# A change to a kernel

A Trainium2 kernel in raw Bass. Each change is traced through the code before it is run; then its result is given, and at the end why.

## The inputs

From the reference program:

~~~python
D_MODEL = 1024
BATCH = 1
SEQ = 1024
DEPTH = 1
GDN_HEADS = 8
GDN_HEAD_DIM = 128
GDN_WIDTH = GDN_HEADS * GDN_HEAD_DIM
SHORT_CONV = 4
CHUNK = 64
CONF_CH = D_MODEL
CONF_KERNEL = 31
N_EXPERTS = 64
TOP_K = 8
N_GROUPS = 8
TOPK_GROUPS = 4
EXPERT_FF = 256
SHARED_FF = 256
ROUTED_SCALE = 2.5
EXPERT_BLOCK = 128
DEEPNORM_ALPHA = (2 * DEPTH) ** 0.25
DEEPNORM_BETA = (8 * DEPTH) ** -0.25
EPS = 1e-6
N_IN = 4 * GDN_WIDTH + 2 * GDN_HEADS + 2 * CONF_CH + 2 * D_MODEL
kernel_name = "hybrid_gdn_conformer_moe_deepnorm"
_drawn_inputs = setup_inputs
def setup_inputs(seed: int = 0) -> dict:
    key = jax.random.key(seed)
    ks = jax.random.split(key, 26)
    L, D = DEPTH, D_MODEL
    f32 = jnp.float32
    def nrm(k, shape, scale):
        return jax.random.normal(k, shape, f32) * scale
    dt = jnp.exp(jax.random.uniform(ks[4], (L, GDN_HEADS), f32, jnp.log(1e-3), jnp.log(1e-1)))
    return {
        "x": nrm(ks[0], (BATCH, SEQ, D), 1.0),
        "w_in": nrm(ks[1], (L, D, N_IN), D ** -0.5),
        "conv_qkv": nrm(ks[2], (L, SHORT_CONV, 3 * GDN_WIDTH), SHORT_CONV ** -0.5),
        "a_log": jnp.log(jax.random.uniform(ks[3], (L, GDN_HEADS), f32, 1.0, 16.0)),
        "dt_bias": dt + jnp.log(-jnp.expm1(-dt)),
        "o_norm_g": 1.0 + nrm(ks[5], (L, GDN_HEAD_DIM), 0.02),
        "w_oa": nrm(ks[6], (L, GDN_WIDTH, D), GDN_WIDTH ** -0.5 * DEEPNORM_BETA),
        "dw_w": nrm(ks[7], (L, CONF_KERNEL, CONF_CH), CONF_KERNEL ** -0.5),
        "dw_b": nrm(ks[8], (L, CONF_CH), 0.02),
        "cln_g": 1.0 + nrm(ks[9], (L, CONF_CH), 0.02),
        "cln_b": nrm(ks[10], (L, CONF_CH), 0.02),
        "w_ob": nrm(ks[11], (L, CONF_CH, D), CONF_CH ** -0.5 * DEEPNORM_BETA),
        "w_o": nrm(ks[12], (L, D, D), D ** -0.5 * DEEPNORM_BETA),
        "ln1_g": 1.0 + nrm(ks[13], (L, D), 0.02),
        "ln1_b": nrm(ks[14], (L, D), 0.02),
        "w_router": nrm(ks[15], (L, D, N_EXPERTS), D ** -0.5),
        "router_bias": nrm(ks[16], (L, N_EXPERTS), 0.01),
        "w_gate_e": nrm(ks[17], (L, N_EXPERTS, D, EXPERT_FF), D ** -0.5),
        "w_up_e": nrm(ks[18], (L, N_EXPERTS, D, EXPERT_FF), D ** -0.5),
        "w_down_e": nrm(ks[19], (L, N_EXPERTS, EXPERT_FF, D), EXPERT_FF ** -0.5 * DEEPNORM_BETA),
        "w_sh_gate": nrm(ks[20], (L, D, SHARED_FF), D ** -0.5),
        "w_sh_up": nrm(ks[21], (L, D, SHARED_FF), D ** -0.5),
        "w_sh_down": nrm(ks[22], (L, SHARED_FF, D), SHARED_FF ** -0.5 * DEEPNORM_BETA),
        "ln2_g": 1.0 + nrm(ks[23], (L, D), 0.02),
        "ln2_b": nrm(ks[24], (L, D), 0.02),
    }
def setup_inputs(seed=0):
    import zlib
    import numpy as np
    out = dict(_drawn_inputs(seed))
    spreads = {}
    factors = {'o_norm_g': 4.456,
     'dw_b': 3.043,
     'cln_g': 4.027,
     'cln_b': 5.512,
     'ln2_g': 2.907,
     'ln2_b': 2.848}
    for name, (base, spread) in spreads.items():
        noise = np.random.default_rng([zlib.crc32(name.encode()), seed]).standard_normal(out[name].shape)
        drawn = base * np.exp(spread * noise) if base else spread * noise
        out[name] = __import__('jax').numpy.asarray(drawn.astype(out[name].dtype))
    for name, factor in factors.items():
        out[name] = (out[name] * factor).astype(out[name].dtype)
    return out
~~~

## The kernel

This version passes the check below. Parts that the changes do not touch are left out, as marked.

~~~python
from contextlib import ExitStack
import concourse.bass as bass
from concourse import mybir
F32 = mybir.dt.float32
F32R = mybir.dt.float32r
I32 = mybir.dt.int32
U32 = mybir.dt.uint32
ALU = mybir.AluOpType
ACT = mybir.ActivationFunctionType
AX = mybir.AxisListType
P = 128
S = 1024
D = 1024
KT = D // P
NT = S // P
HALF = 512
# ... lines 17 to 20 left out
TAPS_S, TAPS_L = 4, 31
E = 64
FF = 256
NGRP = 8
TOPK = 8
# ... lines 26 to 32 left out
MAXB = S * TOPK // P + E
# ... lines 34 to 38 left out
    nc.tensor.matmul(out, w_hi, x_hi, start=first, stop=False)
    nc.tensor.matmul(out, w_hi, x_lo, start=False, stop=False)
    return nc.tensor.matmul(out, w_lo, x_hi, start=False, stop=last)
def alone(eng, passed):
    eng.sem_inc(passed, 1)
class Kernel:
# ... lines 45 to 47 left out
    def sems(self, ctx, *names):
        out = [self.nc.alloc_semaphore(n) for n in names]
        self.stage_sems += out
        return out[0] if len(out) == 1 else out
# ... lines 52 to 56 left out
    def sb(self, ctx, name, shape, dt=F32):
        return ctx.enter_context(self.nc.sbuf_tensor(name, shape, dt))
    def ring(self, ctx, tag):
        r = {}
        r["raw"] = [self.sb(ctx, f"{tag}_raw{j}", [P, KT, P]) for j in range(2)]
        r["hi"] = [self.sb(ctx, f"{tag}_hi{j}", [P, KT, P], F32R) for j in range(2)]
        r["lo"] = [self.sb(ctx, f"{tag}_lo{j}", [P, KT, P], F32R) for j in range(2)]
        r["loaded"] = [self.sems(ctx, f"{tag}_loaded{j}") for j in range(2)]
# ... lines 65 to 76 left out
        self.nc.vector.tensor_tensor(r["lo"][j][:], r["raw"][j][:], r["hi"][j][:].bitcast(F32),
                                     ALU.subtract).then_inc(r["w_ready"], 1)
# ... lines 79 to 81 left out
        nc, ctx, a = self.nc, self.ctx, self.a
        self.passed = nc.alloc_semaphore("passed")
        sb = self.sb
# ... lines 85 to 115 left out
    def load_x(self):
        nc, a = self.nc, self.a
        with ExitStack() as ctx:
# ... lines 119 to 146 left out
            def _(sp):
# ... lines 148 to 158 left out
                    sp.dma_start(r["raw"][j][:], self.w_in_tile(3 * D + j * P)).then_inc(r["loaded"][j], 16)
# ... lines 160 to 172 left out
            def _(pool):
# ... lines 174 to 182 left out
                link(g.affine_select(out=self.ident[:], in_=self.ident[:], compare_op=ALU.not_equal, fill=1.0,
                                     base=0, pattern=[[-1, P]], channel_multiplier=1))
# ... lines 185 to 187 left out
                link(g.affine_select(out=self.last_row[:], in_=self.last_row[:], compare_op=ALU.is_ge, fill=0.0,
                                     base=-(P - 1), pattern=[[0, P]], channel_multiplier=1))
                link(g.memset(self.tri_excl[:], 1.0))
                link(g.affine_select(out=self.tri_excl[:], in_=self.tri_excl[:], compare_op=ALU.is_gt, fill=0.0,
                                     base=0, pattern=[[1, P]], channel_multiplier=-1))
                link(g.memset(self.neg_mask[:], 0.0))
                link(g.affine_select(out=self.neg_mask[:], in_=self.neg_mask[:], compare_op=ALU.is_ge, fill=NEG,
                                     base=0, pattern=[[1, P]], channel_multiplier=-1))
# ... lines 196 to 206 left out
            def _(pe):
# ... lines 208 to 248 left out
            def _(act):
# ... lines 250 to 272 left out
            def _(dve):
                v = nc.vector
                for i in range(NT):
                    dve.wait_ge(hi_done, i + 1)
                    sl = self.x_lo[:, :, i * P:(i + 1) * P].rearrange("p (b k) t -> p b k t", b=2)
                    hi = self.x_hi[:, :, i * P:(i + 1) * P].rearrange("p (b k) t -> p b k t", b=2).bitcast(F32)
# ... lines 279 to 285 left out
                    v.tensor_tensor(r["lo"][j][:], r["raw"][j][:], r["hi"][j][:].bitcast(F32), ALU.subtract
                                    ).then_inc(r["w_ready"], 1)
# ... lines 288 to 323 left out
    def project(self, r, out, j, x_hi, x_lo, steps=range(KT), halves=(0, 1)):
# ... lines 325 to 332 left out
    def delta_net(self):
        nc, sb, a = self.nc, self.sb, self.a
        PAD = TAPS_S - 1
        with ExitStack() as ctx:
# ... lines 337 to 346 left out
            sg = [nxt[:, 0, j, :] for j in range(2)]
# ... lines 348 to 411 left out
            def _(sp):
# ... lines 413 to 422 left out
                    sp.dma_start(r["raw"][n % 2][:], self.w_in_tile(col)).then_inc(r["loaded"][n % 2], 16)
# ... lines 424 to 497 left out
            def _(pe):
# ... lines 499 to 623 left out
            def _(act):
                A = nc.scalar.activation
                def hi(n):
                    j = n % 2
                    act.wait_ge(r["loaded"][j], n // 2 * 16 + 16)
                    if n >= 2:
                        act.wait_ge(pj_done, n - 1)
                    A(r["hi"][j][:], r["raw"][j][:], ACT.Copy).then_inc(r["hi_ready"], 1)
# ... lines 632 to 770 left out
            def _(dve):
                v = nc.vector
                tt, stt = v.tensor_tensor, v.scalar_tensor_tensor
                def lo(n):
                    j = n % 2
                    dve.wait_ge(r["hi_ready"], n + 1)
                    tt(r["lo"][j][:], r["raw"][j][:], r["hi"][j][:].bitcast(F32), ALU.subtract).then_inc(r["w_ready"], 1)
                def conv(G, p, j, part=range(TAPS_S)):
                    if p == 0:
                        return
                    base = conv_no(G, p, j) * 2 * TAPS_S
# ... lines 782 to 787 left out
                    for t in part:
                        w = self.par[:, bass.ds(G * GH + j, 1), R_SC + t * 3 + KIND[p]]
                        for hf in range(2):
                            acc = nxt[:, KIND[p], j, hf * HALF:(hf + 1) * HALF]
                            src = rp[j][:, hf * HALF + t:hf * HALF + t + HALF]
# ... lines 793 to 943 left out
            def _(pool):
# ... lines 945 to 990 left out
    def branches(self):
        nc, sb, a = self.nc, self.sb, self.a
        with ExitStack() as ctx:
# ... lines 994 to 1002 left out
            ht = [sb(ctx, f"br_h{b}", [P, HALF]) for b in range(2)]
# ... lines 1004 to 1007 left out
            o_in = [self.sems(ctx, f"o_in_sem{i}") for i in range(2)]
            uc_in = [self.sems(ctx, f"uc_in{t}") for t in range(2)]
            gt_in = [self.sems(ctx, f"br_gate_in{i}") for i in range(NGB)]
            h_stored = [self.sems(ctx, f"h_stored{b}") for b in range(2)]
            (o_hi, o_lo, mean_done, centred, sqd, var_done, sqrt_done, rstd_done, normed, activated, u_hi, u_lo,
             mm_done, ps_read, h_ready) = self.sems(
# ... lines 1014 to 1021 left out
            def _(sp):
                def tile(n):
# ... lines 1024 to 1027 left out
                    sp.dma_start(r["raw"][n % 2][:], w).then_inc(r["loaded"][n % 2], 16)
# ... lines 1029 to 1038 left out
                def h_store(n):
                    t, br, c = tile_at(n)
                    sp.wait_ge(h_ready, t * KT + c + 1)
                    sp.dma_start(self.h_d[c * P:(c + 1) * P, hs[t]], ht[c % 2][:]).then_inc(h_stored[c % 2], 16)
# ... lines 1043 to 1063 left out
            def _(pe):
# ... lines 1065 to 1095 left out
            def _(act):
                A = nc.scalar.activation
                def hi(n):
                    act.wait_ge(r["loaded"][n % 2], n // 2 * 16 + 16)
                    if n >= 2:
                        act.wait_ge(mm_done, n - 1)
                    A(r["hi"][n % 2][:], r["raw"][n % 2][:], ACT.Copy).then_inc(r["hi_ready"], 1)
                def o_split(t, ks):
                    for k in ks:
# ... lines 1105 to 1107 left out
                        A(src_hi[0][:, k, :], oh[:, k, :], ACT.Copy).then_inc(o_hi, 1)
                def u_split(t, ks):
                    for k in ks:
# ... lines 1111 to 1113 left out
                        A(src_hi[1][:, k, :], uc[:, k, hs[t]], ACT.Copy).then_inc(u_hi, 1)
# ... lines 1115 to 1128 left out
                first, second, every = range(4), range(4, KT), range(KT)
# ... lines 1130 to 1166 left out
            def _(dve):
                v = nc.vector
                tt = v.tensor_tensor
                def lo(n):
                    dve.wait_ge(r["hi_ready"], n + 1)
                    tt(r["lo"][n % 2][:], r["raw"][n % 2][:], r["hi"][n % 2][:].bitcast(F32), ALU.subtract
                       ).then_inc(r["w_ready"], 1)
# ... lines 1174 to 1197 left out
                def gated(n):
# ... lines 1199 to 1207 left out
                    tt(ht[c % 2][:], ps[n % 4][:], gt[n % NGB][:], ALU.mult).then_inc(ps_read, 1)
                    dve.wait_ge(ps_read, n + 1)
                    tt(ht[c % 2][:], ht[c % 2][:], ha[:, c, :], ALU.add).then_inc(h_ready, 1)
                first, second, every = range(4), range(4, KT), range(KT)
# ... lines 1212 to 1243 left out
    def norm_stats(self, dve, y, stats, mv, sem, base, met=None):
# ... lines 1245 to 1247 left out
        dve.wait_ge(sem, base + 2)
# ... lines 1249 to 1251 left out
    def mix_norm(self):
        nc, sb, a = self.nc, self.sb, self.a
        with ExitStack() as ctx:
            wraw = [sb(ctx, f"wo_raw{j}", [P, 2, D]) for j in range(3)]
            wh = sb(ctx, "wo_hi", [P, KT, D], F32R)
            wl = sb(ctx, "wo_lo", [P, KT, D], F32R)
            hraw = [sb(ctx, f"h_raw{j}", [P, KT, P]) for j in range(2)]
            hh = [sb(ctx, f"h_hi{j}", [P, KT, P], F32R) for j in range(2)]
# ... lines 1260 to 1268 left out
            PARTS = KT // 2
            parts = [slice(i * KT // PARTS, (i + 1) * KT // PARTS) for i in range(PARTS)]
            w_in = [self.sems(ctx, f"wo_in{i}") for i in range(PARTS)]
            h_in = [self.sems(ctx, f"h_in{j}") for j in range(2)]
            xr_in = [self.sems(ctx, f"xres_in{j}") for j in range(2)]
            x1_out = [self.sems(ctx, f"x1_out{j}") for j in range(2)]
            (w_hi, w_lo, h_hi, h_lo, par_in, mm_done, res, st, sq, rstd, nrm, x1_ready, tr_done, th, tl) = \
                self.sems(ctx, "wo_hi_s", "wo_lo_s", "h_hi_s", "h_lo_s", "ln1_par", "mix_mm", "ln1_res", "ln1_st",
# ... lines 1277 to 1279 left out
            def _(sp):
# ... lines 1281 to 1283 left out
                def x_tile(i, j):
                    sp.dma_start(y[j][:], a["x"][0, bass.ds(i * P, P), :]).then_inc(xr_in[j], 16)
                w_o = a["w_o"][0].rearrange("(k p) n -> p k n", p=P)
                h_tile(0, 0)
                for i, ks in enumerate(parts):
# ... lines 1289 to 1293 left out
                    sp.dma_start(wraw[i % 3][:], w_o[:, ks, :]).then_inc(w_in[i], 16)
# ... lines 1295 to 1304 left out
            def _(pool):
                with pool.Fori(0, NT // 2) as i2:
                    for j in range(2):
# ... lines 1308 to 1311 left out
                        pool.dma_start(self.x1_d[bass.ds(i * P, P), :], y[j][:]).then_inc(x1_out[j], 16)
# ... lines 1313 to 1315 left out
            def _(pe):
                def transposes(i, j):
                    pe.wait_ge(x1_ready, i + 1)
                    for k in range(KT):
                        last = nc.tensor.transpose(tp[j][:, k // 4, k % 4, :], y[j][:, k * P:(k + 1) * P], self.ident[:])
                    last.then_inc(tr_done, 1)
# ... lines 1322 to 1342 left out
            def _(act):
                A = nc.scalar.activation
                def h_split(n, i2, j, wait):
# ... lines 1346 to 1348 left out
                    A(hh[j][:], hraw[j][:], ACT.Copy).then_inc(h_hi, 1)
                def tile(i, j, more):
# ... lines 1351 to 1355 left out
                    A(self.x1_hi[:, :, bass.ds(i * P, P)].rearrange("p (b k) t -> p b k t", b=2), tp[j][:],
                      ACT.Copy).then_inc(th, 1)
                h_split(0, 0, 0, False)
                for i, ks in enumerate(parts):
                    act.wait_ge(w_in[i], 16)
                    A(wh[:, ks, :], wraw[i % 3][:], ACT.Copy).then_inc(w_hi, 1)
# ... lines 1362 to 1368 left out
            def _(dve):
                v = nc.vector
                def h_split(n, j):
                    dve.wait_ge(h_hi, n + 1)
                    v.tensor_tensor(hl[j][:], hraw[j][:], hh[j][:].bitcast(F32), ALU.subtract).then_inc(h_lo, 1)
                def finish(i, j):
                    dve.wait_ge(th, i + 1)
                    for b in range(2):
                        last = v.tensor_tensor(self.x1_lo[:, 4 * b:4 * b + 4, bass.ds(i * P, P)], tp[j][:, b],
                                               self.x1_hi[:, 4 * b:4 * b + 4, bass.ds(i * P, P)].bitcast(F32),
                                               ALU.subtract)
                    last.then_inc(tl, 1)
                def tile(i, j, i2, more):
# ... lines 1382 to 1391 left out
                    v.tensor_scalar(y[j][:], y[j][:], mv[:, 0:1], rs[:], ALU.subtract, ALU.mult).then_inc(rstd, 1)
# ... lines 1393 to 1400 left out
                for i, ks in enumerate(parts):
                    dve.wait_ge(w_hi, i + 1)
                    v.tensor_tensor(wl[:, ks, :], wraw[i % 3][:], wh[:, ks, :].bitcast(F32), ALU.subtract
# ... lines 1404 to 1406 left out
                with dve.Fori(0, NT // 2 - 1) as i2:
# ... lines 1408 to 1411 left out
    def shared_and_route(self):
        nc, sb, a = self.nc, self.sb, self.a
        with ExitStack() as ctx:
# ... lines 1415 to 1420 left out
            hid = sb(ctx, "sh_hid", [P, 2, S])
# ... lines 1422 to 1446 left out
            nb = sb(ctx, "n_blocks", [P, E])
# ... lines 1448 to 1455 left out
            w_in = [self.sems(ctx, f"sh_in{j}") for j in range(2)]
            y_in = [self.sems(ctx, f"shx_in{j}") for j in range(2)]
            (wr_in, b_in, wd_in, wr_hi, wr_lo, wr_z, r_mm, r_sig, r_tr, dv, pos_done, cnt_done, fill_in, w_hi, w_lo, mm_s,
             act_s, hid_s, hh_s, hl_s, wdh_s, wdl_s, mm_d, y_add, y_out, pool_c, scat, sl_ready, cut) = self.sems(
# ... lines 1460 to 1463 left out
            self.sel_done = self.sems(ctx, "sel_done")
# ... lines 1465 to 1468 left out
            def _(sp):
# ... lines 1470 to 1472 left out
                for m in range(4):
# ... lines 1474 to 1476 left out
                    sp.dma_start(wsr[m % 2][:], w.rearrange("(k p) n -> p k n", p=P)).then_inc(w_in[m % 2], 16)
# ... lines 1478 to 1490 left out
            def _(pe):
# ... lines 1492 to 1503 left out
                def up(m):
                    pe.wait_ge(w_lo, m + 1)
                    if m >= 2:
                        pe.wait_ge(hid_s, m // 2)
# ... lines 1508 to 1527 left out
                pe.wait_ge(hl_s, 2)
# ... lines 1529 to 1538 left out
            def _(act):
                A = nc.scalar.activation
                act.wait_ge(wr_in, 16)
                A(wrh[:], wrr[:], ACT.Copy).then_inc(wr_hi, 1)
                def hi(m):
                    act.wait_ge(w_in[m % 2], (m // 2 + 1) * 16)
                    if m >= 2:
                        act.wait_ge(mm_s, m - 1)
                    A(wsh[m % 2][:], wsr[m % 2][:], ACT.Copy).then_inc(w_hi, 1)
                hi(0)
                hi(1)
                act.wait_ge(r_mm, 1)
                A(sT[:], fl(rps[0:E]), ACT.Sigmoid).then_inc(r_sig, 1)
                for c in range(2):
                    act.wait_ge(mm_s, 2 * c + 1)
                    A(hid[:, c, :], fl(ps[0][:]), ACT.Silu).then_inc(act_s, 1)
                    if c == 0:
                        hi(2)
                        hi(3)
                    act.wait_ge(hid_s, c + 1)
                    A(hidh[:, c, :], hid[:, c, :], ACT.Copy).then_inc(hh_s, 1)
                act.wait_ge(wd_in, 16)
                A(wdh[:], wdr[:], ACT.Copy).then_inc(wdh_s, 1)
            @block.vector
            def _(dve):
# ... lines 1564 to 1570 left out
                def lo(m):
                    dve.wait_ge(w_hi, m + 1)
                    tt(wsl[m % 2][:], wsr[m % 2][:], wsh[m % 2][:].bitcast(F32), ALU.subtract).then_inc(w_lo, 1)
                def hidden(c):
                    dve.wait_ge(mm_s, 2 * c + 2)
                    dve.wait_ge(act_s, c + 1)
                    tt(hid[:, c, :], hid[:, c, :], fl(ps[1][:]), ALU.mult).then_inc(hid_s, 1)
                    dve.wait_ge(hh_s, c + 1)
                    tt(hidl[:, c, :], hid[:, c, :], hidh[:, c, :].bitcast(F32), ALU.subtract).then_inc(hl_s, 1)
                v.memset(wrr[:], 0.0).then_inc(wr_z, 1)
                dve.wait_ge(wr_hi, 1)
                tt(wrl[:], wrr[:], wrh[:].bitcast(F32), ALU.subtract).then_inc(wr_lo, 1)
                lo(0)
                lo(1)
# ... lines 1585 to 1600 left out
                for t in range(NT):
                    sl = slice(t * NGRP, (t + 1) * NGRP)
# ... lines 1603 to 1613 left out
                step(v.tensor_scalar(grk[:], grk[:], 1.0, BIG, ALU.subtract, ALU.mult))
# ... lines 1615 to 1628 left out
                lo(2)
                lo(3)
# ... lines 1631 to 1643 left out
                v.tensor_scalar(si8[:], fl(s8[:]), 1.0, None, ALU.subtract).then_inc(sl_ready, 1)
# ... lines 1645 to 1649 left out
                step(v.tensor_reduce(nb[:], cge[:], AX.X, ALU.add))
                step(v.memset(one_r[:], 1.0))
                step(v.tensor_tensor_scan(nbc[:], one_r[:], nb[:], 0.0, ALU.mult, ALU.add))
                step(tt(nbc[:], nbc[:], nb[:], ALU.subtract))
                step(v.tensor_copy(self.plan[:, :, 0:1], nb[0:1, :].unsqueeze(2)))
                step(v.tensor_copy(self.plan[:, :, 1:2], nbc[0:1, :].unsqueeze(2)))
                hidden(1)
                dve.wait_ge(wdh_s, 1)
                tt(wdl[:], wdr[:], wdh[:].bitcast(F32), ALU.subtract).then_inc(wdl_s, 1)
# ... lines 1659 to 1664 left out
            def _(pool):
# ... lines 1666 to 1668 left out
                g.affine_select(out=lt[:], in_=lt[:], compare_op=ALU.is_gt, fill=0.0, base=0,
                                pattern=[[1, NGRP], [-1, NGRP]], channel_multiplier=0).then_inc(pool_c, 1)
                g.iota(ebase[:], pattern=[[S, E]], base=1, channel_multiplier=0,
                       allow_small_or_imprecise_dtypes=True).then_inc(pool_c, 1)
                g.iota(thr[:], pattern=[[P, NT]], base=0, channel_multiplier=0,
# ... lines 1674 to 1676 left out
                g.iota(pair[:, :, 0:1].rearrange("p (t k) o -> p t (k o)", k=8), pattern=[[P, NT], [0, 8]], base=0,
                       channel_multiplier=1, allow_small_or_imprecise_dtypes=True).then_inc(pool_c, 1)
                g.iota(pair[:, :, 2:3].rearrange("p (t k) o -> p t (k o)", k=8), pattern=[[P * TOPK, NT], [1, TOPK]],
                       base=0, channel_multiplier=TOPK, allow_small_or_imprecise_dtypes=True).then_inc(pool_c, 1)
                pool.wait_ge(pool_c, 7)
                pool.wait_ge(sl_ready, 1)
                for i in range(NT * 8):
                    pool.indirect_dma_start(self.slot_d, bass.IndirectOffsetOnAxis(si8[:, i:i + 1], 0),
                                            pair[:, i, :], None).then_inc(scat, 16)
                pool.wait_ge(scat, NT * 8 * 16)
    def block_tables(self):
        nc, sb = self.nc, self.sb
        Q = E * NT // P
        with ExitStack() as ctx:
            rows = sb(ctx, "slot_rows", [P, Q, P, 3])
            ps = ctx.enter_context(nc.psum_tensor("tab_ps", [P, 3, Q, P], F32))
            r_in, tr_done, tab = self.sems(ctx, "rows_in", "tab_tr", "tab_done")
# ... lines 1694 to 1696 left out
            def _(sp):
# ... lines 1698 to 1700 left out
            def _(dve):
# ... lines 1702 to 1705 left out
                for i, dst in enumerate((self.tok_tab, self.wt_tab, self.row_tab)):
                    dve.wait_ge(tr_done, i + 1)
                    v.tensor_copy(dst[:], ps[:, i].rearrange("p q s -> p (q s)"))
            @block.tensor
            def _(pe):
                for i in range(3):
                    pe.wait_ge(tab, i + 1)
                    for q in range(Q):
                        last = nc.tensor.transpose(ps[:, i, q, :], cols[i][:, q, :], self.ident[:])
                    last.then_inc(tr_done, 1)
# ... lines 1716 to 1726 stand in the diff
            dl = [sb(ctx, f"ed_lo{j}", [P, 2, D], F32R) for j in range(BUFS)]
            xl_d = sb(ctx, "x_landing", [P, D])
            xg = sb(ctx, "x_gather", [P, D])
            xh = sb(ctx, "xg_hi", [P, KT, P], F32R)
            xl = sb(ctx, "xg_lo", [P, KT, P], F32R)
            sg = sb(ctx, "gate_act", [P, FF])
            hid = sb(ctx, "hidden", [P, FF])
            hh = sb(ctx, "hid_hi", [P, 2, P], F32R)
            hl = sb(ctx, "hid_lo", [P, 2, P], F32R)
            yb = sb(ctx, "y_block", [P, D])
            idx_g, idx_s = (sb(ctx, n, [P, 1], U32) for n in ("idx_gather", "idx_scatter"))
            late_rows = sb(ctx, "late_rows", [P, MAXB + NT + LAG], U32)
            gu = ctx.enter_context(nc.psum_tensor("gu_ps", [P, 2, FF], F32))
# ... lines 1740 to 1788 stand in the diff
                def gather(n, column):
                    alone(pool, self.passed)
                    g.tensor_copy(idx_g[:], self.tok_tab[:, column]).then_inc(idx_c, 1)
                    g.tensor_copy(late_rows[:, bass.ds(n + LAG, 1)], self.row_tab[:, column]).then_inc(idx_l, 1)
                    pool.wait_ge(idx_c, n + 1)
                    alone(pool, self.passed)
                    pool.indirect_dma_start(xl_d[:], None, self.x1_d, bass.IndirectOffsetOnAxis(idx_g[:, 0:1], 0),
                                            bounds_check=S - 1, oob_is_err=False).then_inc(xg_in, 16)
                def hand_over(n):
                    pool.wait_ge(xg_in, n * 16 + 16)
                    pool.wait_ge(t_done, n * 2 + 2)
# ... lines 1800 to 1802 left out
                def scatter(n):
# ... lines 1804 to 1806 left out
                    g.tensor_copy(idx_s[:], late_rows[:, bass.ds(n, 1)]).then_inc(idx_t, 1)
                    pool.wait_ge(idx_t, n + 1)
                    pool.wait_ge(y_ready, n + 1)
                    alone(pool, self.passed)
                    pool.indirect_dma_start(self.yr_d, bass.IndirectOffsetOnAxis(idx_s[:, 0:1], 0), yb[:], None,
                                            bounds_check=S * TOPK - 1, oob_is_err=False).then_inc(scat, 16)
                g.memset(xl_d[:], 0.0).then_inc(init, 1)
                g.memset(yb[:], 0.0).then_inc(y_ready, LAG)
                g.memset(late_rows[:, 0:LAG], int(NONE)).then_inc(init, 1)
                pool.sem_inc(t_done, 2)
                pool.dma_start(self.credit_d[0], self.ong[:]).then_inc(scat, 16)
# ... lines 1818 to 1831 stand in the diff
                        pool.wait_ge(t_done, total * 2 + 2)
                        pool.sem_inc(x_here, 1)
                pool.wait_ge(scat, (total + LAG) * 16 + 16)
            @block.tensor
            def _(pe):
                def transposes(gb):
                    pe.wait_ge(x_here, gb + 1)
                    xv = xg[:].rearrange("p (c k) -> p k c", k=KT)
                    for k in range(KT):
                        last = nc.tensor.transpose(xt[:, k // 4, k % 4, :], xv[:, k, :], self.ident[:])
                        if k % 4 == 3:
                            last.then_inc(t_done, 1)
                def gate_up(j, ks):
                    for k in ks:
# ... lines 1846 to 1852 stand in the diff
                        for hf in range(2):
                            last = split3(nc, yp[:, hf, :], hh[:, h, :], hl[:, h, :],
                                          dh[j][:, h, hf * HALF:(hf + 1) * HALF],
# ... lines 1856 to 1933 stand in the diff
                v = nc.vector
# ... lines 1935 to 1972 stand in the diff
        ON_PE = 5
        with ExitStack() as ctx:
            y = [sb(ctx, f"y2_{i}", [P, D]) for i in range(NT)]
            rows = [sb(ctx, f"y_rows{s}", [P, TOPK, D]) for s in range(SETS)]
            g_b = sb(ctx, "ln2_g_b", [P, D])
            b_b = sb(ctx, "ln2_b_b", [P, D])
            stats = [sb(ctx, f"ln2_stats{i}", [P, 2, 6]) for i in range(NT)]
# ... lines 1980 to 1982 left out
            y_in = [self.sems(ctx, f"y2_in{i}") for i in range(NT)]
            dve_rows = [self.sems(ctx, f"y2_rows_dve{s}") for s in range(SETS)]
            pe_rows = [self.sems(ctx, f"y2_rows_pe{s}") for s in range(SETS)]
            par_in, added, pe_sum, st, sq, rc, nrm, fin, out = self.sems(
# ... lines 1987 to 1990 left out
            def _(sp):
                token_rows = self.yr_d.rearrange("(t r) d -> t r d", r=TOPK)
                def rows_in(i):
# ... lines 1994 to 1996 left out
                    for part, arrived in ((slice(0, TOPK - ON_PE), dve_rows), (slice(TOPK - ON_PE, TOPK), pe_rows)):
# ... lines 1998 to 2012 left out
            def _(pe):
# ... lines 2014 to 2024 left out
            def _(act):
# ... lines 2026 to 2029 left out
            def _(dve):
# ... lines 2031 to 2035 left out
                for i in range(NT + 1):
# ... lines 2037 to 2045 left out
                    if i >= 1:
# ... lines 2047 to 2051 left out
                        v.tensor_scalar(y[n][:], y[n][:], mv[n][:, 0:1], rs[n][:], ALU.subtract, ALU.mult).then_inc(nrm, 1)
# ... lines 2053 to 2057 left out
_INS = ["x", "w_in", "conv_qkv", "a_log", "dt_bias", "o_norm_g", "w_oa", "dw_w", "dw_b", "cln_g", "cln_b",
        "w_ob", "w_o", "ln1_g", "ln1_b", "w_router", "router_bias", "w_gate_e", "w_up_e", "w_down_e",
        "w_sh_gate", "w_sh_up", "w_sh_down", "ln2_g", "ln2_b"]
def decoder_layer(nc, *aps, upto=99):
    a = dict(zip(_INS + ["out"], aps))
    ctx = ExitStack()
    with ctx:
        k = Kernel(nc, a)
        k.ctx = ctx
        k.constants()
        with ExitStack() as xctx:
            k.x_hi = k.sb(xctx, "x_hi", [P, KT, S], F32R)
            k.x_lo = k.sb(xctx, "x_lo", [P, KT, S], F32R)
# ... lines 2071 to 2084 left out
        k.plan = k.sb(ctx, "plan", [1, E, 2], I32)
        with ExitStack() as tctx:
# ... lines 2087 to 2099 left out
            k.wt_tab = k.sb(tctx, "wt_tab", [P, E * NT])
# ... lines 2101 to 2104 left out
            k.experts()
# ... lines 2106 to 2122 left out
~~~

## The check

Each version is built for the chip and then run in the instruction-level simulator with its race detector on. The run must end, and the outputs must be finite and agree with the reference within bounds. A version can fail by a data race, a semaphore race, a deadlock, NaN or inf, wrong values, a read of memory that it has not written, or a refusal by the build. The simulator fills memory that was never written with NaN and refuses most reads of bytes that still belong to an earlier tile.

## Change 1, to the kernel above

~~~diff
--- before.py
+++ after.py
@@ -1716,11 +1716,10 @@
     def experts(self):
         nc, sb, a = self.nc, self.sb, self.a
         with ExitStack() as ctx:
-            PIECES = 6
+            GU = 2
             BUFS = 3
-            SLOTS = 6
             LAG = 4
-            raw = [sb(ctx, f"e_raw{q}", [P, 4 * FF]) for q in range(SLOTS)]
+            raw = [sb(ctx, f"e_raw{i}", [P, 2, 4 * FF]) for i in range(GU + 1)]
             wh = [sb(ctx, f"e_hi{j}", [P, KT, 2, FF], F32R) for j in range(BUFS)]
             wl = [sb(ctx, f"e_lo{j}", [P, KT, 2, FF], F32R) for j in range(BUFS)]
             dh = [sb(ctx, f"ed_hi{j}", [P, 2, D], F32R) for j in range(BUFS)]
@@ -1740,49 +1739,56 @@
             xt = ctx.enter_context(nc.psum_tensor("xg_ps", [P, 2, 4, P], F32))
             ht = ctx.enter_context(nc.psum_tensor("ht_ps", [P, 2, P], F32))
             yp = ctx.enter_context(nc.psum_tensor("y_ps", [P, 2, HALF], F32))
-            w_in = [self.sems(ctx, f"e_in{q}") for q in range(SLOTS)]
-            (hi_s, lo_s, xg_in, t_done, xh_s, xl_s, gu_done, sg_s, hid_s, ht_done, hh_s, hl_s, y_done, y_ready,
+            w_in = [self.sems(ctx, f"e_in{i}") for i in range(GU + 1)]
+            (hi_s, lo_s, dhi_s, dlo_s, xg_in, t_done, xh_s, xl_s, gu_done, sg_s, hid_s, ht_done, hh_s, hl_s, y_done, y_ready,
              x_here, idx_c, idx_t, idx_l, scat, init) = self.sems(
-                ctx, "e_hi_s", "e_lo_s", "xg_in", "xg_tr", "xg_hi_s", "xg_lo_s", "gu_done", "sg_s",
+                ctx, "e_hi_s", "e_lo_s", "ed_hi_s", "ed_lo_s", "xg_in", "xg_tr", "xg_hi_s", "xg_lo_s", "gu_done", "sg_s",
                 "hid_s", "ht_done", "hh_s", "hl_s", "yb_done", "yb_ready", "x_here", "idx_moved", "idx_s_s", "idx_late", "y_scat", "e_init")
             block = ctx.enter_context(nc.Block())
             fl = lambda x: x.rearrange("p a b -> p (a b)")
             def piece(j, i):
-                if i < 4:
-                    ks, w = slice(4 * (i // 2), 4 * (i // 2) + 4), i % 2
-                    return raw[i][:].rearrange("p (k f) -> p k f", k=4), wh[j][:, ks, w, :], wl[j][:, ks, w, :]
-                return raw[i][:], dh[j][:, i - 4, :], dl[j][:, i - 4, :]
-            def plan(eng, e):
-                row = self.plan[0:1, bass.ds(e, 1), :]
-                nb = eng.value_load(row[:, :, 0:1].rearrange("p a b -> p (a b)"), min_val=1, max_val=NT)
-                base = eng.value_load(row[:, :, 1:2].rearrange("p a b -> p (a b)"), min_val=0, max_val=MAXB - 1)
-                return nb, base
-            def all_experts(eng, expert):
-                for e in range(BUFS):
-                    expert(e, e, 0, True)
+                if i < GU:
+                    wkf = lambda w: w[j][:, 4 * i:4 * i + 4, :, :].rearrange("p k w f -> p w k f")
+                    return raw[i][:].rearrange("p w (k f) -> p w k f", k=4), wkf(wh), wkf(wl)
+                return raw[i][:], dh[j][:], dl[j][:]
+            def first_block(eng, e):
+                return eng.value_load(self.plan[0:1, bass.ds(e, 1), 1:2].rearrange("p a b -> p (a b)"),
+                                      min_val=0, max_val=MAXB - 1)
+            def blocks(eng, e):
+                return eng.value_load(self.plan[0:1, bass.ds(e, 1), 0:1].rearrange("p a b -> p (a b)"),
+                                      min_val=1, max_val=NT)
+            def all_experts(eng, run):
+                run([(e, e, 0) for e in range(BUFS)])
                 with eng.Fori(1, E // BUFS - 1) as e3:
-                    for j in range(BUFS):
-                        expert(e3 * BUFS + j, j, e3, True)
-                for e in range(E // BUFS * BUFS - BUFS, E):
-                    expert(e, e % BUFS, e // BUFS, e + 2 < E)
+                    run([(e3 * BUFS + j, j, e3) for j in range(BUFS)])
+                run([(e, e % BUFS, e // BUFS) for e in range(E // BUFS * BUFS - BUFS, E)])
+            def expert(eng, e, nb, base, block_of):
+                block_of(0, base, True)
+                with eng.If(nb > 1):
+                    with eng.Fori(1, nb) as b:
+                        block_of(b, base + b, False)
             @block.sync
             def _(sp):
-                def load(e, first):
-                    for i in range(PIECES):
+                def load_gate_up(e, first):
+                    for i in range(GU):
                         if not first:
-                            sp.wait_ge(lo_s, e * PIECES + (i + 1 - SLOTS))
-                        r = piece(0, i)[0]
-                        if i < 4:
-                            w = (a["w_gate_e"], a["w_up_e"])[i % 2]
-                            k0 = 4 * (i // 2)
-                            sp.dma_start(r, w[0, bass.ds(e, 1)].rearrange("o (p k) f -> p (o k) f", k=KT)
-                                         [:, k0:k0 + 4, :]).then_inc(w_in[i], 16)
-                        else:
-                            sp.dma_start(r, a["w_down_e"][0, bass.ds(e, 1)].rearrange("o (c p) n -> p (o c) n", p=P)
-                                         [:, i - 4, :]).then_inc(w_in[i], 16)
-                load(0, True)
-                with sp.Fori(1, E) as e:
-                    load(e, False)
+                            sp.wait_ge(lo_s, e * GU + (i + 1 - GU))
+                        for n, w in enumerate((a["w_gate_e"], a["w_up_e"])):
+                            src = w[0, bass.ds(e, 1)].rearrange("o (p k) f -> p (o k) f", k=KT)[:, 4 * i:4 * i + 4, :]
+                            sp.dma_start(raw[i][:, n, :].rearrange("p (k f) -> p k f", k=4), src).then_inc(w_in[i], 16)
+                def load_down(e, first):
+                    if not first:
+                        sp.wait_ge(dlo_s, e)
+                    for n in range(2):
+                        src = a["w_down_e"][0, bass.ds(e, 1)].rearrange("o (c p) n -> p (o c) n", p=P)[:, n, :]
+                        sp.dma_start(raw[GU][:, n, :], src).then_inc(w_in[GU], 16)
+                load_gate_up(0, True)
+                load_down(0, True)
+                load_gate_up(1, False)
+                with sp.Fori(2, E) as e:
+                    load_gate_up(e, False)
+                    load_down(e - 1, False)
+                load_down(E - 1, False)
             @block.gpsimd
             def _(pool):
                 g = nc.gpsimd
@@ -1818,14 +1824,13 @@
                 pool.sem_inc(idx_l, LAG)
                 pool.wait_ge(init, 2)
                 with pool.Fori(0, E) as e:
-                    nb, base = plan(pool, e)
+                    nb, base = blocks(pool, e), first_block(pool, e)
                     with pool.Fori(0, nb) as b:
                         n = base + b
                         gather(n, bass.ds(e * NT + b, 1))
                         scatter(n)
                         hand_over(n)
-                total = pool.value_load(self.plan[0:1, E - 1, 1:2], min_val=0, max_val=MAXB - 1) + \
-                    pool.value_load(self.plan[0:1, E - 1, 0:1], min_val=1, max_val=NT)
+                total = first_block(pool, E - 1) + blocks(pool, E - 1)
                 for late in range(LAG):
                     scatter(total + late)
                     if late == 0:
@@ -1846,7 +1851,8 @@
                         last = split3(nc, fl(gu[:]), xh[:, k, :], xl[:, k, :], fl(wh[j][:, k, :, :]), fl(wl[j][:, k, :, :]),
                                       k == 0, k == KT - 1)
                     return last
-                def down(j, gb):
+                def down(e, j, gb):
+                    pe.wait_ge(dlo_s, e + 1)
                     pe.wait_ge(hl_s, gb + 1)
                     pe.wait_ge(y_ready, gb + LAG)
                     for h in range(2):
@@ -1856,78 +1862,94 @@
                                           dl[j][:, h, hf * HALF:(hf + 1) * HALF], h == 0, h == 1)
                     last.then_inc(y_done, 1)
                 def hid_t(gb):
-                    pe.wait_ge(hid_s, gb + 1)
                     for h in range(2):
                         last = nc.tensor.transpose(ht[:, h, :], hid[:, h * P:(h + 1) * P], self.ident[:])
                     last.then_inc(ht_done, 1)
-                def blk(e, j, j_prev, gb, first):
-                    pe.wait_ge(xl_s, gb * 2 + 1)
-                    if first:
-                        pe.wait_ge(lo_s, e * PIECES + 2)
-                    gate_up(j, range(0, 4))
-                    pe.wait_ge(xl_s, gb * 2 + 2)
-                    if first:
-                        pe.wait_ge(lo_s, e * PIECES + 4)
-                    gate_up(j, range(4, 6))
-                    transposes(gb + 1)
-                    gate_up(j, range(6, 8)).then_inc(gu_done, 1)
-                    if j_prev is not None:
-                        down(j_prev, gb - 1)
-                    hid_t(gb)
-                def expert(e, j, nth, more):
-                    nb, base = plan(pe, e)
-                    blk(e, j, (j + BUFS - 1) % BUFS if not isinstance(e, int) or e > 0 else None, base, True)
-                    with pe.If(nb > 1):
-                        with pe.Fori(1, nb) as b:
-                            blk(e, j, j, base + b, False)
+                def run(experts):
+                    nb, base = blocks(pe, experts[0][0]), first_block(pe, experts[0][0])
+                    for i, (e, j, _) in enumerate(experts):
+                        following = experts[i + 1][0] if i + 1 < len(experts) else None
+                        loaded = []
+                        def blk(b, gb, first):
+                            prev = not first or not isinstance(e, int) or e > 0
+                            if prev:
+                                pe.wait_ge(hid_s, gb)
+                            pe.wait_ge(xl_s, gb * 2 + 1)
+                            if first:
+                                pe.wait_ge(lo_s, e * GU + 1)
+                            gate_up(j, range(0, 4))
+                            if prev:
+                                hid_t(gb - 1)
+                            pe.wait_ge(xl_s, gb * 2 + 2)
+                            transposes(gb + 1)
+                            if first:
+                                if following is not None:
+                                    loaded.extend((blocks(pe, following), first_block(pe, following)))
+                                pe.wait_ge(lo_s, e * GU + 2)
+                            gate_up(j, range(4, 8)).then_inc(gu_done, 1)
+                            if prev and first:
+                                down(e - 1, (j + BUFS - 1) % BUFS, gb - 1)
+                            elif prev:
+                                down(e, j, gb - 1)
+                        expert(pe, e, nb, base, blk)
+                        if following is not None:
+                            nb, base = loaded
                 transposes(0)
-                all_experts(pe, expert)
-                nb, base = plan(pe, E - 1)
-                pe.wait_ge(lo_s, E * PIECES)
-                down((E - 1) % BUFS, base + nb - 1)
+                all_experts(pe, run)
+                nb, base = blocks(pe, E - 1), first_block(pe, E - 1)
+                pe.wait_ge(hid_s, base + nb)
+                hid_t(base + nb - 1)
+                down(E - 1, (E - 1) % BUFS, base + nb - 1)
             @block.scalar
             def _(act):
                 A = nc.scalar.activation
                 def hi(j, nth, i):
                     r, h, _ = piece(j, i)
-                    act.wait_ge(w_in[i], (nth * BUFS + j) * 16 + 16)
-                    A(h, r, ACT.Copy).then_inc(hi_s, 1)
+                    act.wait_ge(w_in[i], (nth * BUFS + j) * 32 + 32)
+                    A(h, r, ACT.Copy).then_inc(hi_s if i < GU else dhi_s, 1)
                 def x_hi(b):
                     A(xh[:, 4 * b:4 * b + 4, :], xt[:, b], ACT.Copy).then_inc(xh_s, 1)
+                def hid_hi(gb):
+                    act.wait_ge(ht_done, gb + 1)
+                    A(hh[:], ht[:], ACT.Copy).then_inc(hh_s, 1)
                 def y_move(gb):
                     act.wait_ge(y_done, gb + 1)
                     act.wait_ge(scat, (gb + LAG) * 16 + 16)
                     A(yb[:], fl(yp[:]), ACT.Copy).then_inc(y_ready, 1)
-                def blk(gb, prev, split):
-                    split(0, 1, 2, 3)
-                    act.wait_ge(gu_done, gb + 1)
-                    A(sg[:], gu[:, 0, :], ACT.Silu).then_inc(sg_s, 1)
-                    for b in range(2):
-                        act.wait_ge(t_done, gb * 2 + 5 + b)
-                        x_hi(b)
-                    if prev:
-                        y_move(gb - 1)
-                    act.wait_ge(ht_done, gb + 1)
-                    A(hh[:], ht[:], ACT.Copy).then_inc(hh_s, 1)
-                    split(4, 5)
-                def expert(e, j, nth, more):
-                    nb, base = plan(act, e)
-                    def split(*pieces):
-                        for i in pieces if more else ():
-                            hi((j + 2) % BUFS, nth + (j + 2) // BUFS, i)
-                    blk(base, not isinstance(e, int) or e > 0, split)
-                    with act.If(nb > 1):
-                        with act.Fori(1, nb) as b:
-                            blk(base + b, True, lambda *pieces: None)
-                for i in range(PIECES):
+                def run(experts):
+                    for e, j, nth in experts:
+                        nb, base = blocks(act, e), first_block(act, e)
+                        def blk(b, gb, first):
+                            def split(i):
+                                ahead = 2 if i < GU else 1
+                                if first and (not isinstance(e, int) or e + ahead < E):
+                                    hi((j + ahead) % BUFS, nth + (j + ahead) // BUFS, i)
+                            prev = not first or not isinstance(e, int) or e > 0
+                            split(0)
+                            if prev:
+                                hid_hi(gb - 1)
+                            act.wait_ge(t_done, gb * 2 + 5)
+                            x_hi(0)
+                            split(1)
+                            act.wait_ge(gu_done, gb + 1)
+                            A(sg[:], gu[:, 0, :], ACT.Silu).then_inc(sg_s, 1)
+                            act.wait_ge(t_done, gb * 2 + 6)
+                            x_hi(1)
+                            split(2)
+                            if prev:
+                                y_move(gb - 1)
+                        expert(act, e, nb, base, blk)
+                for i in range(GU):
                     hi(0, 0, i)
                 act.wait_ge(t_done, 4)
                 x_hi(0)
                 x_hi(1)
-                for i in range(PIECES):
+                hi(0, 0, GU)
+                for i in range(GU):
                     hi(1, 0, i)
-                all_experts(act, expert)
-                nb, base = plan(act, E - 1)
+                all_experts(act, run)
+                nb, base = blocks(act, E - 1), first_block(act, E - 1)
+                hid_hi(base + nb - 1)
                 y_move(base + nb - 1)
             @block.vector
             def _(dve):
@@ -1935,38 +1957,48 @@
                 tt = v.tensor_tensor
                 def lo(e, j, i):
                     r, h, l = piece(j, i)
-                    dve.wait_ge(hi_s, e * PIECES + i + 1)
-                    tt(l, r, h.bitcast(F32), ALU.subtract).then_inc(lo_s, 1)
+                    if i < GU:
+                        dve.wait_ge(hi_s, e * GU + i + 1)
+                        tt(l, r, h.bitcast(F32), ALU.subtract).then_inc(lo_s, 1)
+                    else:
+                        dve.wait_ge(dhi_s, e + 1)
+                        tt(l, r, h.bitcast(F32), ALU.subtract).then_inc(dlo_s, 1)
                 def x_lo(gb, b):
                     dve.wait_ge(xh_s, gb * 2 + b + 1)
                     s = slice(4 * b, 4 * b + 4)
                     tt(xl[:, s, :], xt[:, b], xh[:, s, :].bitcast(F32), ALU.subtract).then_inc(xl_s, 1)
-                def blk(e, b, gb, split):
-                    split(0, 1, 2, 3)
-                    dve.wait_ge(sg_s, gb + 1)
-                    v.scalar_tensor_tensor(out=hid[:], in0=sg[:], scalar=self.wt_tab[:, bass.ds(e * NT + b, 1)],
-                                           in1=gu[:, 1, :], op0=ALU.mult, op1=ALU.mult).then_inc(hid_s, 1)
-                    x_lo(gb + 1, 0)
-                    x_lo(gb + 1, 1)
+                def hid_lo(gb):
                     dve.wait_ge(hh_s, gb + 1)
                     tt(hl[:], ht[:], hh[:].bitcast(F32), ALU.subtract).then_inc(hl_s, 1)
-                    split(4, 5)
-                def expert(e, j, nth, more):
-                    nb, base = plan(dve, e)
-                    def split(*pieces):
-                        for i in pieces if more else ():
-                            lo(e + 2, (j + 2) % BUFS, i)
-                    blk(e, 0, base, split)
-                    with dve.If(nb > 1):
-                        with dve.Fori(1, nb) as b:
-                            blk(e, b, base + b, lambda *pieces: None)
-                for i in range(PIECES):
+                def run(experts):
+                    for e, j, _ in experts:
+                        nb, base = blocks(dve, e), first_block(dve, e)
+                        def blk(b, gb, first):
+                            def split(i):
+                                ahead = 2 if i < GU else 1
+                                if first and (not isinstance(e, int) or e + ahead < E):
+                                    lo(e + ahead, (j + ahead) % BUFS, i)
+                            split(0)
+                            if not first or not isinstance(e, int) or e > 0:
+                                hid_lo(gb - 1)
+                            x_lo(gb + 1, 0)
+                            dve.wait_ge(sg_s, gb + 1)
+                            v.scalar_tensor_tensor(out=hid[:], in0=sg[:], scalar=self.wt_tab[:, bass.ds(e * NT + b, 1)],
+                                                   in1=gu[:, 1, :], op0=ALU.mult, op1=ALU.mult).then_inc(hid_s, 1)
+                            x_lo(gb + 1, 1)
+                            split(1)
+                            split(2)
+                        expert(dve, e, nb, base, blk)
+                for i in range(GU):
                     lo(0, 0, i)
                 x_lo(0, 0)
                 x_lo(0, 1)
-                for i in range(PIECES):
+                lo(0, 0, GU)
+                for i in range(GU):
                     lo(1, 1, i)
-                all_experts(dve, expert)
+                all_experts(dve, run)
+                nb, base = blocks(dve, E - 1), first_block(dve, E - 1)
+                hid_lo(base + nb - 1)
     def final_norm(self):
         nc, sb, a = self.nc, self.sb, self.a
         SETS = 4
~~~

### Trace

1. The hunks in order.
- Setup: `PIECES`/`SLOTS` give way to `GU = 2`. `raw` becomes 3 buffers `[P, 2, 4*FF]`.
- Semaphores: `w_in` becomes 3. `dhi_s` and `dlo_s` are new.
- Helpers: `piece`, `first_block`, `blocks`, `all_experts` and `expert` are rewritten.
- SP: `load_gate_up(e)` and `load_down(e-1)` are staggered.
- Pool: only the plan loads change spelling.
- PE: `down` gains a wait on `dlo_s`. `hid_t(gb-1)` moves into the middle of block gb's gate/up. The next expert's plan is loaded early.
- ACT and DVE: `hid_hi`/`hid_lo` for gb-1 move into block gb, and down weights are split one expert ahead. Each of PE, ACT and DVE gets a tail.

2. Space and names. `raw` was 6 x 4096 = 24576 B and is now 3 x 8192 = 24576 B, so there is no growth. The unpacking has 22 targets (16 on the first line, 6 on the second) and 22 strings (10 and 12). Both agree.

3. Are the new operands legal? For i < 2, `raw[i]` is seen as [P,2,4,256]. `wkf(wh)` has steps w 256, k 512, f 1, counts 2, 4, 256. That is three free dims beside the partition. The Trainium skill's page on DVE scalar operands names the tensor-tensor layout as three 3-D patterns, and its SBUF page carries partitions separately, so three free dims fit. The down piece is [P,2,1024] against `dh[j][:]` [P,2,1024]. Values: `raw[i][:, n, :]` holds gate for n=0 and up for n=1, k from 4i to 4i+3, which matches w and k in `wh`.

4. Do two DMAs on one semaphore blur a wait? `w_in[i]` receives 16+16 per expert, and `hi` waits for `(nth * BUFS + j) * 32 + 32`: 32 for expert 0, 64 for expert 1, 2048 for expert 63. The count is reached only when both transfers are full. The next pair starts after `sp.wait_ge(lo_s, e * GU + (i + 1 - GU))`: e=1, i=0 needs 1, which is `lo(0,0,0)`; e=2, i=1 needs 4, which is `lo(1,1,1)`. That subtract followed ACT's read through `hi_s`. `load_down(e)` needs `dlo_s >= e`, the lo of e-1. No later increment can fill an earlier count.

5. Order of splits. ACT issues gu0, down0, gu1, then in expert e gu(e+2) pieces 0 and 1, then down(e+1). SP issues gu0, down0, gu1, gu2, down1, ..., gu63, down62, down63. The orders agree. `lo` waits `e * GU + i + 1`, giving 5 and 6 for expert 2, as ACT counts. The trips are 0-2, then e3 = 1..19 for 3-59, then 60-63. At e=62 only the down piece runs, for 63; at 63 nothing does. Total `lo_s` 128, `dlo_s` 64.

6. Are weight buffers free when rewritten? Expert e writes `wh[(e+2)%3]`, last read by expert e-1. ACT has waited `gu_done` for e-1's last block before its Silu. Closed. `dh[(e+1)%3]` belonged to e-2. Its last `down` concerns a block no later than gb-2, because e-1 has at least one block. `split(2)` precedes `y_move(gb-1)`, but `y_move(gb-2)` of the previous block helps: it waited `y_done >= gb-1`, exactly that `down`. The `dl` write follows through `dhi_s`. Example: down3 into buffer 0 in expert 2, after expert 0's last down was awaited in expert 1.

7. PE block gb: `pe.wait_ge(hid_s, gb)` means stt(gb-1) has read `gu` and `sg`, and it waited `sg_s`, so ACT's read of the `gu` bank ended too. `gate_up` may overwrite. `hid` for gb-1 is written as well, so `hid_t(gb-1)` reads finished data. Block 0 skips both, with no predecessor.

8. `hid_t` now lands inside the open gu accumulation. Does it clear bits there? `gu` is [P,2,256] fp32 = 2048 B, a whole bank, and `yp` halves of 2048 B must each keep to one bank. `xt` is 4096 B and `ht` 1024 B in other banks. By the PSUM page a first-flag clears only its own bank, so the partial sum survives.

9. `ht` reuse: `down(gb-2)` in block gb-1 waited `hl_s >= gb-1`, after both ACT and DVE read `ht`. Then `hid_t(gb-1)` writes. `hid` overwrite by stt(gb) comes after `hid_lo(gb-1)`, which waits `hh_s >= gb`, which follows `ht_done >= gb`. Closed. `hh` write in `hid_hi(gb-1)` versus `down(gb-2)`: ACT's `y_move(gb-2)` already waited `y_done >= gb-1`. `hl` inherits this through `hh_s`.

10. `xh`/`xl` halves. ACT `x_hi(0)` waits `t_done >= gb*2+5`: 2 initial + 2(gb+1) + 1. Those transposes follow `gate_up(0..3)`, and the TensorE page says matmuls complete in program order, so half 0 is unread. Half 1 is still needed by `gate_up(4..7)` after the transposes, yet `x_hi(1)` comes after `gu_done >= gb+1`. `x_lo` follows each through `xh_s`. `xt` bank 0 is read while PE may write bank 1: separate banks. `transposes(gb+1)` waits `xl_s >= gb*2+2`, so the old `xt` is consumed.

11. Is there a cycle? In block gb, PE reaches `hid_t(gb-1)` needing only work of block gb-1. ACT then runs `hid_hi`, DVE `hid_lo`. PE transposes, ACT `x_hi(0)`, PE second gate half, ACT Silu, DVE stt, ACT `x_hi(1)`. `down(gb-1)` needs `hl_s >= gb` and `y_ready >= gb+3`, the latter `y_move(gb-2)`. ACT's `split(1)` before `gu_done` needs a load gated by `lo_s >= 2e+4`, reached in expert e-1. `split(2)` needs a load gated by `dlo_s >= e+1`, also expert e-1. No cycle.

12. Pool. `y_move(gb-1)` needs `scatter(gb+2)`, which needs `y_move(gb-2)` and `hand_over(gb+1)` with `t_done >= 2gb+4`, met in block gb-1. `transposes(gb+1)` needs `hand_over(gb+1)`, behind `scatter(gb+1)` and so `y_move(gb-3)`. At the end `scatter(total)` precedes the extra `x_here`, needing `y_move(total-4)`. Lines 1800-1802 and 1804-1806 are left out and untouched.

13. Tails: PE waits `hid_s >= base+nb`, transposes, then `down` wants `dlo_s >= 64` and `hl_s >= total`. `hid_hi(total-1)`, `hid_lo(total-1)` and `y_move(total-1)` exist, the last needing scatter up to total+2, which needs only `y_move(total-2)`. Complete.

14. PE's early plan loads: `loaded.extend` runs only in the `first` call, outside the If, so both values exist on every path. The number of loads matches the old code. They live across the inner loop, and the Trainium skill does not say how many registers a queue has; this small doubt remains.

15. Weighing. No fault was found. The riskiest new access is ACT's down split into `dh[(e+1)%3]` ahead of `y_move(gb-1)`, closed by the previous block's `act.wait_ge(y_done, gb + 1)`. Next is `hid_t` inside the accumulation, closed by bank sizes. The forecast is a pass.

Verdict before the run: it passes the check (chance of passing: 86 in 100).

### Result

The version passed the check. It also gave the right result on a Trainium2 chip.

## Why change 1 passed

A near version failed with a data race:

~~~text
RaceCondition: Single-core race (core 0)
WRITE(ed_hi0) without proper synchronization with prior op READ(ed_hi0) which is PE instruction #6823, but this WRITE is only synchronized with PE instructions through #6817.
Prior Instruction I-14523 :  PE Matmult out=[dt.float32@y_ps_set+512:[[1024, 128], [1, 512]]] in=[dt.float32r@ed_hi0_set+512:[[2048, 128], [1, 512]], dt.float32r@hid_lo_set:[[256, 128], [1, 128]]] start_tensor_calc=False stop_tensor_calc=False tile_size=(128, 128) tile_position=(0, 0) 
[cut]
~~~

From that version to this one (the hunks that bear on the fault; 10 others are left out):

~~~diff
--- before.py
+++ after.py
@@ -1846,5 +1852,6 @@
                                       k == 0, k == KT - 1)
                     return last
-                def down(j, gb):
+                def down(e, j, gb):
+                    pe.wait_ge(dlo_s, e + 1)
                     pe.wait_ge(hl_s, gb + 1)
                     pe.wait_ge(y_ready, gb + LAG)
@@ -1914,6 +1922,7 @@
                         def blk(b, gb, first):
                             def split(i):
-                                if first and (not isinstance(e, int) or e + 2 < E):
-                                    hi((j + 2) % BUFS, nth + (j + 2) // BUFS, i)
+                                ahead = 2 if i < GU else 1
+                                if first and (not isinstance(e, int) or e + ahead < E):
+                                    hi((j + ahead) % BUFS, nth + (j + ahead) // BUFS, i)
                             prev = not first or not isinstance(e, int) or e > 0
                             split(0)
@@ -1962,6 +1976,7 @@
                         def blk(b, gb, first):
                             def split(i):
-                                if first and (not isinstance(e, int) or e + 2 < E):
-                                    lo(e + 2, (j + 2) % BUFS, i)
+                                ahead = 2 if i < GU else 1
+                                if first and (not isinstance(e, int) or e + ahead < E):
+                                    lo(e + ahead, (j + ahead) % BUFS, i)
                             split(0)
                             if not first or not isinstance(e, int) or e > 0:
~~~

In the near version ACT rewrites the down weights while PE still owes one `down` for the previous expert. In the first block gb of expert e, PE runs the `down` of block gb-1, which reads expert e-1's buffer, only after its gate/up. ACT reaches `split(2)` before `y_move(gb - 1)`, so it has seen only `y_done` for block gb-2.

The line that keeps this right is `ahead = 2 if i < GU else 1`. The down piece goes to buffer (e+1)%3, which was expert e-2's. That expert's last `down` is of block gb-2 at the latest, and the previous block's `act.wait_ge(y_done, gb + 1)` covers it.

The near version used `hi((j + 2) % BUFS, ...)` for all three pieces. Buffer (e+2)%3 is expert e-1's, the one the pending `down` reads. The message names this pair: a WRITE of `ed_hi0` against a PE Matmult into `y_ps` reading `ed_hi0` and `hid_lo`, with PE progress known only through #6817 when the read is #6823. `gu_done` does not cover that read.

DVE's `lo(e + 2, ...)` wrote `dl` in the same way; whether it would be reported was not run. Gate/up may stay two ahead, since `gu_done` covers their last reader. The new `dlo_s` wait in `down` orders the later split before its use. The rule, that a rewrite by another engine, with no barrier between, needs a wait covering the buffer's last read, comes from the message and the code.

The trace in hindsight. The forecast was right. Step 6 decided it: it separated expert e-1's buffer from expert e-2's and found the `y_done` wait of the previous block. Recounted, the figures hold: 22 names, 2048 for expert 63, `lo_s` 128, `dlo_s` 64, and `y_ready >= gb+3` met by `y_move(gb-2)`. Step 12 rested partly on the left-out lines around `hand_over` and `scatter`. The pass settles step 14's register doubt for this build, and step 3's operand shapes for the build and for the chip run.

To carry over. When a consumer is moved one block later in a software pipeline, recount for each buffer ring how far ahead its writer may run, and find the wait already passed that covers the delayed last read.
